# A change to a kernel

A Trainium2 kernel in raw Bass. Each change is traced through the code before it is run; then its result is given, and at the end why.

## The inputs

From the reference program:

~~~python
D_MODEL = 2048
BATCH = 1
SEQ = 256
DEPTH = 2
DEC_BATCH = 1
DEC_SEQ = 32
PAST_LEN = 512
CHUNK = 64
N_META = 16
N_A = DEPTH // 2
N_B = DEPTH - N_A
A_INNER = 2 * D_MODEL
A_HEADS = 8
A_HEAD_DIM = A_INNER // A_HEADS
CONV_W = 4
B_HEADS = 16
B_HEAD_DIM = D_MODEL // B_HEADS
B_WIDTH = B_HEADS * B_HEAD_DIM
Q_BLOCK = 128
EPS = 1e-6
kernel_name = "yoco_mlstm_fox_streaming_step"
~~~

The reference program's inputs, by name, type and shape:

~~~text
x_prompt: float32 [1, 256, 2048]
x_sample: float32 [1, 32, 2048]
cache_k: float32 [1, 512, 16, 128]
cache_v: float32 [1, 512, 16, 128]
cache_logf: float32 [1, 512, 16]
state_C: float32 [1, 1, 8, 512, 512]
state_n: float32 [1, 1, 8, 512]
state_m: float32 [1, 1, 8]
state_conv: float32 [1, 1, 3, 4096]
meta_tokens: float32 [16, 2048]
a_norm_g: float32 [1, 2048]
a_w_in: float32 [1, 2048, 8192]
a_conv_w: float32 [1, 4, 4096]
a_conv_b: float32 [1, 4096]
a_wq: float32 [1, 8, 512, 512]
a_wk: float32 [1, 8, 512, 512]
a_wv: float32 [1, 8, 512, 512]
a_w_gate: float32 [1, 12288, 16]
a_b_gate: float32 [1, 16]
a_out_g: float32 [1, 8, 512]
a_skip: float32 [1, 4096]
a_w_out: float32 [1, 4096, 2048]
kv_norm_g: float32 [2048]
w_kvf: float32 [2048, 4112]
b_f: float32 [16]
k_norm_g: float32 [16, 128]
b_norm_g: float32 [1, 2048]
b_w_in: float32 [1, 2048, 4096]
q_norm_g: float32 [1, 16, 128]
b_w_out: float32 [1, 2048, 2048]
~~~

## The kernel

This version passes the check below. Parts that the changes do not touch are left out, as marked.

~~~python
from contextlib import ExitStack
import concourse.bass as bass
from concourse import mybir
F32 = mybir.dt.float32
F32R = mybir.dt.float32r
ALU = mybir.AluOpType
ACT = mybir.ActivationFunctionType
AX = mybir.AxisListType
P = 128
D = 2048
KD = D // P
HEADS = 8
HD = 512
HT = HD // P
INNER = HEADS * HD
META, SEQ, DEC, PAST = 16, 256, 32, 512
TP = META + SEQ
T = TP + DEC
TILES = [(0, 128), (128, 128), (256, T - 256)]
TAIL = T - 256
# ... lines 21 to 23 left out
EPS = 1e-6
NEG = -1e30
SLOTS = 4
CW = 256
GRP = 4
BH = 16
GROUPS = BH // GRP
TQ = T - META
QT = [(0, 128), (128, 128), (TQ - 128, 128)]
CONV_N = XW - PAD
class Count:
    def __init__(self, a, b=0, loop=0):
        self.a, self.b, self.loop = a, b, loop
    def __add__(self, k):
        return Count(self.a + k, self.b, self.loop)
    def times(self, k):
        return Count(self.a * k, self.b * k, self.loop)
    def turn(self, n):
        assert self.b % n == 0
        return self.a % n
    def rounds(self, n):
        assert self.b % n == 0
        return Count(self.a // n, self.b // n, self.loop)
    @property
    def value(self):
        return self.loop * self.b + self.a if self.b else self.a
def wait(eng, sem, count):
    if isinstance(count, Count):
        if count.b or count.a > 0:
            eng.wait_ge(sem, count.value)
    elif count > 0:
        eng.wait_ge(sem, count)
class Own:
    def __init__(self, eng, sem, start=0):
        self.eng, self.sem, self.n = eng, sem, start
    def done(self, instruction):
        instruction.then_inc(self.sem, 1)
        self.n += 1
    def wait(self, back=0):
        self.eng.wait_ge(self.sem, self.n - back)
# ... lines 64 to 66 left out
def trunk(nc, i, o):
    whole = ExitStack()
    with whole:
        def sem(name):
            return whole.enter_context(nc.semaphore(name))
        def sb(name, shape, dt=F32, stack=whole):
            return stack.enter_context(nc.sbuf_tensor(name, shape, dt))
        acc = [whole.enter_context(nc.psum_tensor(f"acc{b}", [P, 512], F32)) for b in range(4)]
        aux = [whole.enter_context(nc.psum_tensor(f"aux{b}", [P, 512], F32)) for b in range(4)]
        ident = sb("ident", [P, P])
        ones = sb("ones", [P, P])
        xT = sb("xT", [P, KD, T])
        par = sb("par", [P, 400])
        cell = sb("cell", [1, 1])
        rstd_row = sb("rstd_row", [P, T])
# ... lines 82 to 85 left out
        SC0, GA0, GKV0, GB0, N00 = 224, 320, 336, 352, 368
# ... lines 87 to 89 left out
        used = sem("used")
        acc_free = [sem(f"acc_free{b}") for b in range(4)]
        dve_own = sem("dve_own")
        act_own = sem("act_own")
        pool_own = sem("pool_own")
        def load_chunk(sp, n, src):
            s = n.turn(SLOTS)
            wait(sp, lo_made, n + (1 - SLOTS))
            sp.dma_start(raw[:, s, :, :], src.rearrange("(k p) c -> p k c", p=P)).then_inc(landed[s], 16)
        def high_part(act, n):
            s = n.turn(SLOTS)
            wait(act, landed[s], (n.rounds(SLOTS) + 1).times(16))
            wait(act, used, n + (1 - SLOTS))
            act.activation(w_hi[:, s, :, :], raw[:, s, :, :], ACT.Copy).then_inc(hi_made, 1)
        def low_part(dve, n):
            s = n.turn(SLOTS)
# ... lines 106 to 112 stand in the diff
                u = tile + m
                b = u.turn(4)
                width = x_hi.shape[-1]
# ... lines 116 to 121 stand in the diff
                    pe.matmul(acc[b][:, 0:width], wh, x_hi[:, k0 + k, :], start=st, stop=False)
                    pe.matmul(acc[b][:, 0:width], wh, x_lo[:, k0 + k, :], start=False, stop=False)
                    mm = pe.matmul(acc[b][:, 0:width], wl, x_hi[:, k0 + k, :], start=False,
                                   stop=last and k == 3)
            mm.then_inc(used, 1)
# ... lines 127 to 129 left out
        xg_hi = sb("xg_hi", [P, KD, T], F32R, ph)
        xg_lo = sb("xg_lo", [P, KD, T], F32R, ph)
        q_new = sb("q_new", [P, HEADS, HT, DEC], F32, ph)
        conv_end = sb("conv_end", [P, 2, PAD, 32], F32, ph)
        gate_sum = aux[3]
# ... lines 135 to 155 stand in the diff
            own.done(dve.tensor_tensor(t, t, v, ALU.mult))
            own.wait()
            own.done(dve.tensor_scalar(t, t, -0.5, 1.5, ALU.mult, ALU.add))
# ... lines 159 to 267 stand in the diff
        kt_in = sb("kt_in", [STRIP, 2, HD], F32, ph)
        S_in = sb("S_in", [P, 576], F32, ph)
# ... lines 270 to 276 left out
        n0 = sb("n0", [P, HT], F32, ph)
# ... lines 278 to 290 left out
        wg = sb("wg", [P, 12, 40], F32, p1)
# ... lines 292 to 316 left out
        row = {name: sb(f"row_{name}", [HEADS, T], F32, pg) for name in
               ("ig", "g", "abs", "e", "l", "lf", "F", "u", "M")}
# ... lines 319 to 356 left out
        LAST = HEADS - 1
# ... lines 358 to 387 left out
        def state_turns(ahead, chunk, event, head0):
# ... lines 389 to 420 left out
                side(END_OUT, j, Count(LAST))
            for n, j, tile in last_out_steps:
# ... lines 423 to 428 stand in the diff
                    col = h.times(HD) + CW * (j // 4)
                    src = i["a_w_in"][0, 512 * (j % 4):512 * (j % 4 + 1), bass.ds(col.value, CW)]
                    load_chunk(sp, n, src)
                def qkv_load(n, h, j):
                    w = (i["a_wq"], i["a_wk"], i["a_wv"])[j // 2]
                    src = w[0].rearrange("h r c -> (h r) c")[bass.ds(h.times(HD).value, HD),
                                                             CW * (j % 2):CW * (j % 2 + 1)]
                    load_chunk(sp, n, src)
                def z_load(n, h, j):
                    col = h.times(HD) + (INNER + CW * (j // 4))
# ... lines 439 to 446 stand in the diff
                            xm_load(n, h + 1, j)
                        else:
# ... lines 449 to 467 left out
            def _(act):
# ... lines 469 to 488 left out
                def take_qkv(h, n, j, tile):
                    for m in range(2):
                        u = tile + m
                        src = acc[u.turn(4)]
                        wait(act, used, n + 1)
                        d = 2 * (j % 2) + m
                        dst = (q_T, k_T, v_T)[(j - 8) // 2]
                        if dst is q_T:
                            act.activation(q_new[:, h.value, d, :], src[:, TP:T], ACT.Copy)
                        act.activation(dst[:, d, :], src[:, 0:T], ACT.Copy,
                                       scale=HD ** -0.5 if dst is k_T else 1.0).then_inc(acc_free[u.turn(4)], 1)
                def turn(h, first=False):
                    for n, j, tile in mix_steps(h):
# ... lines 502 to 504 left out
                        if 4 <= j < 7 and not first:
# ... lines 506 to 515 stand in the diff
                h = Count(LAST)
                for n, j, tile in last_z[:4]:
                    high_part(act, n + 2)
# ... lines 519 to 524 left out
                def rows_1():
                    act.wait_ge(g_dve, 1)
                    act.activation(row["e"][:, :], row["abs"][:, :], ACT.Exp, scale=-1.0).then_inc(g_act, 1)
# ... lines 528 to 628 left out
                def head0(j):
                    if j == 0:
# ... lines 631 to 633 left out
                        act.dma_start(a_row[:, :, :], a_dram.unsqueeze(0).to_broadcast([P, HEADS, DEC])).then_inc(g_decay, 16)
                        high_values(Count(0))
                        high_tails(Count(0))
# ... lines 637 to 650 stand in the diff
                        u = tile + (m - m0)
                        wait(dve, used, n + 1)
                        dve.tensor_tensor(xm[:, m, PAD:PAD + TP], acc[u.turn(4)][:, 0:TP], rstd_row[:, 0:TP], ALU.mult)
# ... lines 654 to 657 left out
                    state = par[:, SC0:SC0 + 96].rearrange("p (j m) -> p m j", m=32)
# ... lines 659 to 689 left out
                def gate_weights(h):
# ... lines 691 to 693 left out
                    dve.tensor_copy(wg[:, :, 32:40], wg_in[:, :, 8:16]).then_inc(wg_ready, 1)
                def take_pairs(h):
# ... lines 696 to 700 left out
                    dve.tensor_copy(S_st[0:TAIL, 480:528], aux[1][0:TAIL, T - P:T - P + TAIL])\
                       .then_inc(post_free[1], 1)
# ... lines 703 to 708 stand in the diff
                            convolve(h + 1, j - 8)
                        if j == 2 and not first:
                            gate_weights(h + -1)
                        if j == 3:
                            take_xm(h + 1, 0, n, tile)
                        if j == 4 and not first:
# ... lines 715 to 728 stand in the diff
                def take_z(n, m0, tile):
                    for m in (m0, m0 + 1):
                        u = tile + (m - m0)
                        wait(dve, used, n + 1)
# ... lines 733 to 971 left out
            def _(pe):
# ... lines 973 to 1000 left out
                def x_products(n, j, tile):
                    products(pe, n, tile, xg_hi, xg_lo, 4 * (j % 4), j % 4 == 0, j % 4 == 3)
                def qkv_products(h, n, j, tile):
                    wait(pe, qkv_ready, (h + 1).times(HT))
                    x = (xc_hi, xc_lo) if j < 12 else (xm_hi, xm_lo)
                    products(pe, n, tile, *x, 0, True, True)
                def turn(h, first=False):
                    for n, j, tile in mix_steps(h):
                        if 4 <= j < 8 and not first:
                            post(h + -1, (2 * j - 8, 2 * j - 7))
                        if j < 8:
# ... lines 1012 to 1022 stand in the diff
                for n, j, tile in last_z[:4]:
                    post(Count(LAST - 1), (2 * j, 2 * j + 1))
                    x_products(n, j, tile)
# ... lines 1026 to 1119 left out
                def chunk(kind, h, n, j, tile):
                    if kind == "z":
                        x_products(n, j, tile)
                    else:
                        wait(pe, hz_ready, (h + 1).times(HT))
# ... lines 1125 to 1128 left out
                state_turns(lambda n: None, chunk, event, head0)
# ... lines 1130 to 1136 stand in the diff
                        pool.dma_start(wg_in[:, 4 * g:4 * g + 4, :], gate_rows[g, h.value]).then_inc(wg_landed, 16)
                def store_pairs(h):
# ... lines 1139 to 1142 left out
                    for s, r0 in enumerate((0, 16)):
                        pool.dma_start(tail_dram[h.value, :, s, :], S_st[r0:r0 + 32, 480:528]).then_inc(pair_stored, 16)
# ... lines 1145 to 1156 left out
                def masks():
# ... lines 1158 to 1170 left out
                    pool.affine_select(out=mask[0:32, SS0:SS0 + TAIL], in_=mask[0:32, SS0:SS0 + TAIL], compare_op=ALU.is_ge,
                                       fill=NEG, base=-16, pattern=[[1, TAIL]], channel_multiplier=-1).then_inc(g_mask, 1)
                    pool.wait_ge(g_mask, 9)
                    pool.memset(mask[0:32, SP0 + 16:SP0 + TAIL], NEG).then_inc(g_mask, 1)
                    pool.wait_ge(g_mask, 10)
                def turn(h, first=False):
# ... lines 1177 to 1180 left out
                    wait(pool, qkv_ready, h.times(HT) + HT)
                    settled(own, cell[:, :])
                    pool.dma_start(s_dram[h.value], skipped[:, :, :]).then_inc(skip_stored, 16)
                    if not first:
# ... lines 1185 to 1190 stand in the diff
                for k in range(1, LAST):
# ... lines 1192 to 1354 left out
            def _(sp):
                for j in range(SLOTS, 16):
                    kv_chunk_load(sp, Count(C_OUT + j), Count(0), j)
                for k in range(1, GROUPS):
                    g = Count(k)
                    for n, j, _ in steps(g):
                        kv_chunk_load(sp, n, g, j)
                for j in range(SLOTS):
                    fox_load(sp, Count(C_FOX + j), "Q", 0, j)
                for b in range(3):
                    sp.wait_ge(t_free[b], 3 * GROUPS)
                store_values(sp, Count(GROUPS - 1), last_out)
# ... lines 1367 to 1472 left out
                def inverse_rms():
                    act.wait_ge(v_made, 1)
                    act.activation(ntmp[:, 1, :], ntmp[:, 0, :], ACT.Ln).then_inc(n_ln, 1)
                    act.wait_ge(n_ln, 1)
                    act.activation(rstd_row[:, :], ntmp[:, 1, :], ACT.Exp, scale=-0.5).then_inc(n_exp, 1)
# ... lines 1478 to 1482 left out
                def squares(k0):
                    for k in range(k0, k0 + 4):
                        if k >= 2:
                            act.wait_ge(x_sum, k - 1)
                        act.activation(sq[:, k % 2, :], xT[:, k, :], ACT.Square).then_inc(x_sq, 1)
                def high_x(k0):
                    for k in range(k0, k0 + 4):
                        act.activation(xk_hi[:, k, :], xT[:, k, :], ACT.Copy,
                                       scale=par[:, GKV0 + k:GKV0 + k + 1]).then_inc(xk_hi_made, 1)
# ... lines 1492 to 1504 left out
                def step(ins):
                    own.done(ins)
                    own.wait()
# ... lines 1508 to 1579 left out
                    step(dve.tensor_copy(r["low"], aux[3][32:32 + BH, 0:T]))
# ... lines 1581 to 1603 left out
                def low_x(k0):
                    for k in range(k0, k0 + 4):
                        dve.wait_ge(xk_hi_made, k + 1)
                        dve.scalar_tensor_tensor(xk_lo[:, k, :], xT[:, k, :], par[:, GKV0 + k:GKV0 + k + 1],
                                                 xk_hi[:, k, :].bitcast(F32), ALU.mult, ALU.subtract).then_inc(xk_lo_made, 1)
# ... lines 1609 to 1699 left out
        LAST_G = GROUPS - 1
        WA, WB, WZ = META + P, TP, TAIL
        CA, CB, BW = 0, WA, 160
# ... lines 1703 to 1716 left out
        Pf, Ps = sb("Pf", [P, 640], F32, p4), sb("Ps", [P, 640], F32, p4)
        mx, nm, sm, rc = (sb(n, [P, 2], F32, p4) for n in ("mx", "nm", "sm", "rc"))
        mxs, sms = sb("mxs", [P, 4], F32, p4), sb("sms", [P, 4], F32, p4)
        PT, PT2 = sb("PT", [P, 512], F32, p4), sb("PT2", [P, GRP, BW], F32, p4)
        PTs = sb("PTs", [P, 4, P], F32, p4)
        zg = sb("zg", [P, GRP, TQ], F32, p4)
        oz_hi, oz_lo = sb("oz_hi", [P, GRP, TQ], F32R, p4), sb("oz_lo", [P, GRP, TQ], F32R, p4)
# ... lines 1724 to 1728 left out
        (xb_hi_made, xb_lo_made, F_high, F_low, f_set, sel_made, kc_landed, kt_landed, v_landed, gq_landed,
         q_squared, q_var, q_ln, q_exp, q_final, max_ready, probs_ready, max_new, probs_new, zg_made, oz_hi_made,
         oz_ready, use_ready, y_stored) = (sem("a_" + n) for n in (
             "xb_hi_made", "xb_lo_made", "F_high", "F_low", "set", "sel_made", "kc_landed", "kt_landed",
# ... lines 1733 to 1741 stand in the diff
        order, at = [], A_FOX
        def add(kind, g):
            global_at = at
            for j in range(8):
                tile = global_at + (2 * j if kind == "OUT" else 2 * (j // 4))
                order.append((Count(C_FOX + len(order)), kind, g, j, Count(tile), []))
            return global_at + (16 if kind == "OUT" else 4)
        at = add("Q", 0)
# ... lines 1750 to 1763 stand in the diff
        at = add("OUT", LAST_G)
        for k, slot in enumerate(order[first:]):
            slot[5].extend((LAST_G, e) for e in Y_OUT.get(k, "").split())
        assert len(order) == 24 * GROUPS
        USE, uses = {}, 0
        TILE = {(kind, g): tile.a for _, kind, g, j, tile, _ in order if j == 0}
# ... lines 1770 to 1776 stand in the diff
            eng.wait_ge(use_free[u % 4], u // 4 + 1)
        def written(eng, u):
            eng.wait_ge(use_ready, u + 1)
        with nc.Block() as block:
            @block.sync
            def _(sp):
                for n, kind, g, j, _, _ in order[SLOTS:]:
                    fox_load(sp, n, kind, g, j)
                for c in range(4):
                    cut = slice(c * 512, (c + 1) * 512)
                    for t, dst in enumerate((o["y_prompt"][0, 0:P, cut], o["y_prompt"][0, P:256, cut],
                                             o["y_sample"][0, :, cut])):
                        freed(sp, use(LAST_G, f"y{c}", t))
                        src = y_tok[:, t, cut] if t < 2 else y_tok[P - DEC:P, t, cut]
                        sp.dma_start(dst, src).then_inc(y_stored, 16)
                sp.wait_ge(y_stored, 16 * 12)
# ... lines 1793 to 1831 left out
            def _(act):
# ... lines 1833 to 1857 left out
                def exps(g, x):
# ... lines 1859 to 1862 left out
                    act.activation(Pf[:, 256:256 + WB], ab[:, CB:CB + WB], ACT.Exp, bias=nm[:, 1:2],
                                   accum_out=sm[:, 1:2]).then_inc(use_free[u % 4], 1)
                def exps_new(g):
                    u = use(g, "Y")
                    act.wait_ge(max_new, g + 1)
                    act.activation(Ps[:, 0:PAST], aux[u % 4][:, 0:PAST], ACT.Exp, bias=mxs[:, 3:4],
                                   accum_out=sms[:, 0:1]).then_inc(use_free[u % 4], 1)
                    act.activation(Ps[:, PAST:PAST + WZ], aux[(u + 1) % 4][:, 0:WZ], ACT.Exp, bias=mxs[:, 3:4],
                                   accum_out=sms[:, 1:2]).then_inc(use_free[(u + 1) % 4], 1)
                def take_probs(g, x):
                    u = use(g, f"T{x}")
# ... lines 1874 to 1888 stand in the diff
                        wait(act, acc_free[b], z_tile.rounds(4) + 1)
                    act.activation(zg[:, :, :], zg[:, :, :], ACT.Silu).then_inc(zg_made, 1)
                def high_oz(g, m):
                    freed(act, use(g, f"O{m}"))
                    hi = oe_hi if g == LAST_G else oz_hi
                    act.activation(hi[:, m, :], zg[:, m, :], ACT.Copy).then_inc(oz_hi_made, 1)
                def take_y(c):
                    for t in (0, 2):
                        u = use(LAST_G, f"y{c}", t)
                        written(act, u)
                        act.activation(y_tok[:, t, c * 512:(c + 1) * 512], aux[u % 4][:, :],
                                       ACT.Copy).then_inc(use_free[u % 4], 1)
# ... lines 1901 to 1921 left out
                def high_x(k0):
                    for k in range(k0, k0 + 4):
                        act.activation(xb_hi[:, k, :], xT[:, k, META:T], ACT.Copy,
                                       scale=par[:, GB0 + k:GB0 + k + 1]).then_inc(xb_hi_made, 1)
# ... lines 1926 to 1943 left out
                def step(ins):
                    own.done(ins)
                    own.wait()
# ... lines 1947 to 2058 left out
                def low_x(k0):
                    for k in range(k0, k0 + 4):
                        dve.wait_ge(xb_hi_made, k + 1)
                        dve.scalar_tensor_tensor(xb_lo[:, k, :], xT[:, k, META:T], par[:, GB0 + k:GB0 + k + 1],
                                                 xb_hi[:, k, :].bitcast(F32), ALU.mult, ALU.subtract).then_inc(xb_lo_made, 1)
# ... lines 2064 to 2094 left out
            def _(pe):
                def free_bank(u):
                    if u >= 4:
                        freed(pe, u - 4)
                    return aux[u % 4]
# ... lines 2100 to 2134 left out
                def scores_new(g):
# ... lines 2136 to 2144 left out
                    mm.then_inc(use_ready, 1)
                    bank = free_bank(u + 1)
# ... lines 2147 to 2151 left out
                    mm.then_inc(use_ready, 1)
                def turn_probs(g, x):
                    u = use(g, f"T{x}")
                    pe.wait_ge(probs_ready, GRP * g + x + 1)
                    bank = free_bank(u)
# ... lines 2157 to 2178 stand in the diff
                    pe.matmul(bank[:, 0:256], v_all[:, 1, d], PT[:, 256:512], start=False, stop=True)
# ... lines 2180 to 2182 left out
                    pe.matmul(bank[:, P:TQ], v_all[:, 2, d], PT2[:, x, :], start=False, stop=True,
                              skip_group_check=True).then_inc(use_ready, 1)
                def turn_y(c):
                    tile = TILE["OUT", LAST_G] + 4 * c
                    for u in range(tile, tile + 4):
                        pe.wait_ge(acc_free[u % 4], u // 4 + 1)
                    for t, (t0, _) in enumerate(QT):
                        bank = free_bank(use(LAST_G, f"y{c}", t))
# ... lines 2191 to 2213 left out
                for n, kind, g, j, tile, events in order:
# ... lines 2215 to 2223 stand in the diff
                        event(*e)
def kernel(**inputs):
# ... lines 2226 to 2230 left out
    ins = {name: nc.dram_tensor(f"in_{name}", arrays[f"in_{name}"].shape, F32, kind="ExternalInput").ap()
# ... lines 2232 to 2247 left out
~~~

## The check

Each version is built for the chip and then run in the instruction-level simulator with its race detector on. The run must end, and the outputs must be finite and agree with the reference within bounds. A version can fail by a data race, a semaphore race, a deadlock, NaN or inf, wrong values, a read of memory that it has not written, or a refusal by the build. The simulator fills memory that was never written with NaN and refuses most reads of bytes that still belong to an earlier tile.

## Change 1, to the kernel above

~~~diff
--- before.py
+++ after.py
@@ -106,7 +106,7 @@
             wait(dve, hi_made, n + 1)
             dve.tensor_tensor(w_lo[:, s, :, :], raw[:, s, :, :], w_hi[:, s, :, :].bitcast(F32),
                               ALU.subtract).then_inc(lo_made, 1)
-        def products(pe, n, tile, x_hi, x_lo, k0, first, last):
+        def products(pe, n, tile, x_hi, x_lo, k0, first, last, ready=None):
             s = n.turn(SLOTS)
             wait(pe, lo_made, n + 1)
             for m in range(2):
@@ -116,6 +116,8 @@
                 if first:
                     wait(pe, acc_free[b], u.rounds(4))
                 for k in range(4):
+                    if ready and not m:
+                        ready(k)
                     wh = w_hi[:, s, k, m * P:(m + 1) * P]
                     wl = w_lo[:, s, k, m * P:(m + 1) * P]
                     st = first and k == 0
@@ -135,21 +137,14 @@
         U_COL, EM_COL, WP_COL, WS_COL = 0, 32, 64, 96
         STRIP = 96
         SP0, SS0 = 480, 528
-        p0 = ExitStack()
-        x_tok = sb("x_tok", [P, 3, D], F32, p0)
-        sq_junk = sb("sq_junk", [P, D], F32, p0)
-        rows = sb("rows", [P, 4, P], F32, p0)
-        small = sb("small", [P, 8, 3], F32, p0)
-        diag = sb("diag", [P, 3, P], F32, p0)
-        p0.close()
-        x_in, par_in = sem("x_in"), sem("par_in")
+        x_in = [sem(f"x_in{b}") for b in range(3)]
+        gain_in, par_in = sem("gain_in"), sem("par_in")
         id_zero, id_set = sem("id_zero"), sem("id_set")
         turned, taken = sem("turned"), sem("taken")
         par_turned, par_taken = sem("par_turned"), sem("par_taken")
-        x_hi_made = sem("x_hi_made")
-        ss_ready, mean_ready, ln_ready = sem("ss_ready"), sem("mean_ready"), sem("ln_ready")
-        diag_ready, bcast_ready = sem("diag_ready"), sem("bcast_ready")
-        prep_done = sem("prep_done")
+        x_hi_made, x_lo_made = sem("x_hi_made"), sem("x_lo_made")
+        rms_dve, rms_act = sem("rms_dve"), sem("rms_act")
+        bcast_ready = sem("bcast_ready")
         def newton(dve, own, y, v, t):
             own.done(dve.tensor_tensor(t, y, y, ALU.mult))
             own.wait()
@@ -159,109 +154,16 @@
             own.wait()
             own.done(dve.tensor_tensor(y, y, t, ALU.mult))
             own.wait()
-        with nc.Block() as block:
-            @block.sync
-            def _(sp):
-                for j in range(SLOTS):
-                    load_chunk(sp, Count(j), i["a_w_in"][0, 512 * j:512 * (j + 1), 0:CW])
-            @block.scalar
-            def _(act):
-                act.dma_start(x_tok[0:META, 0, :], i["meta_tokens"]).then_inc(x_in, 16)
-                act.dma_start(x_tok[META:P, 0, :], i["x_prompt"][0, 0:112, :]).then_inc(x_in, 16)
-                act.dma_start(x_tok[:, 1, :], i["x_prompt"][0, 112:240, :]).then_inc(x_in, 16)
-                act.dma_start(x_tok[0:16, 2, :], i["x_prompt"][0, 240:256, :]).then_inc(x_in, 16)
-                act.dma_start(x_tok[16:TAIL, 2, :], i["x_sample"][0]).then_inc(x_in, 16)
-                own = Own(act, act_own)
-                act.wait_ge(x_in, 80)
-                act.wait_ge(prep_done, 1)
-                for t, (_, n) in enumerate(TILES):
-                    own.done(act.activation(sq_junk[0:n, :], x_tok[0:n, t, :], ACT.Square,
-                                            accum_out=small[0:n, 0, t:t + 1]))
-                    own.wait()
-                act.activation(small[:, 1, :], small[:, 0, :], ACT.Copy, scale=1.0 / D).then_inc(ss_ready, 1)
-                act.wait_ge(mean_ready, 1)
-                own.done(act.activation(small[:, 3, :], small[:, 2, :], ACT.Ln))
-                own.wait()
-                act.activation(small[:, 4, :], small[:, 3, :], ACT.Exp, scale=-0.5).then_inc(ln_ready, 1)
-                act.wait_ge(par_taken, 1)
-                for k in range(KD):
-                    act.wait_ge(taken, k + 1)
-                    act.activation(xg_hi[:, k, :], xT[:, k, :], ACT.Copy,
-                                   scale=par[:, GA0 + k:GA0 + k + 1]).then_inc(x_hi_made, 1)
-            @block.gpsimd
-            def _(pool):
-                for r, (name, src) in enumerate([
-                        ("conv_w", i["a_conv_w"][0].rearrange("j (m p) -> j m p", p=P)),
-                        ("conv_b", i["a_conv_b"].rearrange("a (m p) -> (a m) p", p=P)),
-                        ("skip", i["a_skip"].rearrange("a (m p) -> (a m) p", p=P)),
-                        ("out_g", i["a_out_g"][0].rearrange("h (m p) -> h m p", p=P)),
-                        ("state", i["state_conv"][0, 0].rearrange("j (m p) -> j m p", p=P)),
-                        ("a_norm", i["a_norm_g"].rearrange("a (m p) -> (a m) p", p=P)),
-                        ("kv_norm", i["kv_norm_g"].rearrange("(m p) -> m p", p=P)),
-                        ("b_norm", i["b_norm_g"].rearrange("a (m p) -> (a m) p", p=P)),
-                        ("n0", i["state_n"][0, 0].rearrange("h (m p) -> h m p", p=P))]):
-                    tile, row, count = [(0, 0, 128), (1, 0, 32), (1, 32, 32), (1, 64, 32), (2, 0, 96),
-                                        (3, 0, 16), (3, 16, 16), (3, 32, 16), (3, 48, 32)][r]
-                    if len(src.shape) == 3:
-                        src = src.rearrange("a b c -> (a b) c")
-                    pool.dma_start(rows[row:row + count, tile, :], src).then_inc(par_in, 16)
-                pool.memset(cell[:, :], 0.0).then_inc(pool_own, 1)
-                pool.memset(ident[:, :], 0.0).then_inc(id_zero, 1)
-                pool.wait_ge(id_zero, 1)
-                pool.affine_select(out=ident[:, :], in_=ident[:, :], compare_op=ALU.not_equal, fill=1.0,
-                                   base=0, pattern=[[-1, P]], channel_multiplier=1).then_inc(id_set, 1)
-            @block.tensor
-            def _(pe):
-                pe.wait_ge(id_set, 1)
-                pe.wait_ge(x_in, 80)
-                for k in range(KD):
-                    if k >= 4:
-                        pe.wait_ge(taken, k - 3)
-                    for t, (t0, n) in enumerate(TILES):
-                        mm = pe.transpose(acc[k % 4][:, t0:t0 + n], x_tok[0:n, t, k * P:(k + 1) * P],
-                                          ident[0:n, 0:n])
-                    mm.then_inc(turned, 1)
-                    if k == 1:
-                        pe.wait_ge(par_in, 16 * 9)
-                        for r, (c0, n) in enumerate([(0, 128), (128, 96), (224, 96), (320, 80)]):
-                            mm = pe.transpose(aux[0][:, c0:c0 + n], rows[0:n, r, :], ident[0:n, 0:n])
-                        mm.then_inc(par_turned, 1)
-                pe.wait_ge(diag_ready, 1)
-                for t, (t0, n) in enumerate(TILES):
-                    mm = pe.matmul(aux[1][:, t0:t0 + n], ones[0:n, :], diag[0:n, t, 0:n], start=True, stop=True)
-                mm.then_inc(bcast_ready, 1)
-            @block.vector
-            def _(dve):
-                own = Own(dve, dve_own)
-                dve.memset(small[:, :, :], 1.0).then_inc(prep_done, 1)
-                own.done(dve.memset(ones[:, :], 1.0))
-                def low(k):
-                    dve.wait_ge(x_hi_made, k + 1)
-                    dve.scalar_tensor_tensor(xg_lo[:, k, :], xT[:, k, :], par[:, GA0 + k:GA0 + k + 1],
-                                             xg_hi[:, k, :].bitcast(F32), ALU.mult, ALU.subtract)
-                for k in range(KD):
-                    dve.wait_ge(turned, k + 1)
-                    dve.tensor_copy(xT[:, k, :], acc[k % 4][:, 0:T]).then_inc(taken, 1)
-                    if k == 1:
-                        dve.wait_ge(par_turned, 1)
-                        dve.tensor_copy(par[:, :], aux[0][:, 0:400]).then_inc(par_taken, 1)
-                dve.wait_ge(ss_ready, 1)
-                dve.tensor_scalar(small[:, 2, :], small[:, 1, :], EPS, None, ALU.add).then_inc(mean_ready, 1)
-                dve.wait_ge(par_taken, 1)
-                dve.wait_ge(ln_ready, 1)
-                dve.wait_ge(mean_ready, 1)
-                newton(dve, own, small[:, 4, :], small[:, 2, :], small[:, 5, :])
-                dve.wait_ge(id_set, 1)
-                for t, (_, n) in enumerate(TILES):
-                    ins = dve.tensor_scalar(diag[0:n, t, :], ident[0:n, :], small[0:n, 4, t:t + 1], None, ALU.mult)
-                ins.then_inc(diag_ready, 1)
-                dve.wait_ge(taken, KD)
-                for k in range(KD):
-                    low(k)
-                dve.wait_ge(bcast_ready, 1)
-                own.done(dve.tensor_copy(rstd_row[:, :], aux[1][:, 0:T]))
-                own.wait()
-        own_dve0 = 1 + 4 + 1
+        START = (0, 4, 1, 5, 2, 6, 3, 7)
+        TURN0, BESIDE0 = range(0, 6), {0: range(6, 9), 1: range(9, 12), 2: range(12, 14), 3: range(14, 16)}
+        p0 = ExitStack()
+        x_tok = sb("x_tok", [P, 3, D], F32, p0)
+        pad3 = sb("pad3", [P, 8810], F32, p0)
+        sq_junk = sb("sq_junk", [P, D], F32, p0)
+        rows = sb("rows", [P, 5, P], F32, p0)
+        small = sb("small", [P, 8, 3], F32, p0)
+        diag = sb("diag", [P, 3, P], F32, p0)
+        p0.close()
         mask = sb("mask", [P, 576], F32, ph)
         zs = sb("zs", [P, HT, T], F32, ph)
         k_in, v_in = sb("k_in", [P, 2, HD], F32R, ph), sb("v_in", [P, 2, HD], F32R, ph)
@@ -423,6 +325,14 @@
                 ahead(n)
                 chunk("o", Count(LAST), n, j, tile)
         with nc.Block() as block:
+            PARAMS = [("kv_norm", i["kv_norm_g"].rearrange("(m p) -> m p", p=P), 3, 0, 16),
+                      ("b_norm", i["b_norm_g"].rearrange("a (m p) -> (a m) p", p=P), 3, 16, 16),
+                      ("n0", i["state_n"][0, 0].rearrange("h (m p) -> (h m) p", p=P), 3, 32, 32),
+                      ("conv_w", i["a_conv_w"][0].rearrange("j (m p) -> (j m) p", p=P), 0, 0, 128),
+                      ("conv_b", i["a_conv_b"].rearrange("a (m p) -> (a m) p", p=P), 1, 0, 32),
+                      ("skip", i["a_skip"].rearrange("a (m p) -> (a m) p", p=P), 1, 32, 32),
+                      ("out_g", i["a_out_g"][0].rearrange("h (m p) -> (h m) p", p=P), 1, 64, 32),
+                      ("state", i["state_conv"][0, 0].rearrange("j (m p) -> (j m) p", p=P), 2, 0, 96)]
             @block.sync
             def _(sp):
                 def xm_load(n, h, j):
@@ -439,8 +349,11 @@
                     load_chunk(sp, n, i["a_w_in"][0, 512 * (j % 4):512 * (j % 4 + 1), bass.ds(col.value, CW)])
                 def out_load(n, h, j):
                     load_chunk(sp, n, i["a_w_out"][0, bass.ds(h.times(HD).value, HD), CW * j:CW * (j + 1)])
-                for j in range(SLOTS, 8):
-                    xm_load(Count(j), Count(0), j)
+                sp.dma_start(rows[0:16, 4, :], i["a_norm_g"].rearrange("a (m p) -> (a m) p", p=P)).then_inc(gain_in, 16)
+                for n, j in enumerate(START):
+                    if n == 1:
+                        sp.wait_ge(x_in[0], 80)
+                    xm_load(Count(n), Count(0), j)
                 def turn(h):
                     for n, j, _ in mix_steps(h):
                         if j < 8:
@@ -506,10 +419,52 @@
                             by_token(h + -1, (2 * j - 6, 2 * j - 5))
                         if j >= 8:
                             take_qkv(h, n, j, tile)
+                for b, part in enumerate((slice(0, D // 4), slice(D // 4, D // 2), slice(D // 2, D))):
+                    for dst, src in ((x_tok[:, 1, part], i["x_prompt"][0, 112:240, part]),
+                                     (x_tok[META:P, 0, part], i["x_prompt"][0, 0:112, part]),
+                                     (x_tok[0:META, 0, part], i["meta_tokens"][:, part]),
+                                     (x_tok[0:16, 2, part], i["x_prompt"][0, 240:256, part]),
+                                     (x_tok[16:TAIL, 2, part], i["x_sample"][0][:, part])):
+                        act.dma_start(dst, src).then_inc(x_in[b], 16)
+                act.wait_ge(rms_dve, 1)
+                act.activation(sq_junk[:, 0:2], ones[:, 0:2], ACT.Copy)
+                own = Own(act, act_own)
+                def high_x(ks):
+                    for k in ks:
+                        act.wait_ge(taken, k + 1)
+                        act.activation(xg_hi[:, k, :], xT[:, k, :], ACT.Copy,
+                                       scale=par[:, GA0 + k:GA0 + k + 1]).then_inc(x_hi_made, 1)
+                def squares(t):
+                    n = TILES[t][1]
+                    if t == 0:
+                        for b in range(3):
+                            act.wait_ge(x_in[b], 80)
+                    else:
+                        own.wait()
+                    own.done(act.activation(sq_junk[0:n, :], x_tok[0:n, t, :], ACT.Square,
+                                            accum_out=small[0:n, 0, t:t + 1]))
+                def mean_squares():
+                    own.wait()
+                    act.activation(small[:, 1, :], small[:, 0, :], ACT.Copy, scale=1.0 / D).then_inc(rms_act, 1)
+                def inverse_rms():
+                    act.wait_ge(rms_dve, 2)
+                    own.done(act.activation(small[:, 3, :], small[:, 2, :], ACT.Ln))
+                    own.wait()
+                    act.activation(small[:, 4, :], small[:, 3, :], ACT.Exp, scale=-0.5).then_inc(rms_act, 1)
                 high_part(act, Count(0))
+                act.wait_ge(par_taken, 1)
+                high_x(range(0, 4))
+                high_x(range(4, 6))
                 high_part(act, Count(1))
-                for j in range(8):
-                    high_part(act, Count(j + 2))
+                for n in range(8):
+                    high_part(act, Count(n + 2))
+                    high_x(BESIDE0.get(n, ()))
+                    if n in (1, 2, 3):
+                        squares(n - 1)
+                    if n == 3:
+                        mean_squares()
+                    if n == 4:
+                        inverse_rms()
                 turn(Count(0), first=True)
                 for k in range(1, LAST):
                     turn(Count(k))
@@ -637,14 +592,42 @@
                 state_turns(ahead, lambda kind, h, n, j, tile: None, event, head0)
             @block.vector
             def _(dve):
-                own = Own(dve, dve_own, own_dve0)
-                own.wait()
+                own = Own(dve, dve_own)
                 def step(ins):
                     own.done(ins)
                     own.wait()
-                dve.memset(S_in[:, 0:40], 0.0)
+                own.done(dve.memset(ones[:, :], 1.0))
+                dve.memset(small[:, :, :], 1.0).then_inc(rms_dve, 1)
                 dve.memset(wg[:, :, :], 0.0)
                 dve.memset(xm[:, :, 0:PAD], 0.0).then_inc(mix_set, 1)
+                def take_x(k):
+                    dve.wait_ge(turned, k + 1)
+                    dve.tensor_copy(xT[:, k, :], aux[k % 3][:, 0:T]).then_inc(taken, 1)
+                def low_x(k):
+                    dve.wait_ge(x_hi_made, k + 1)
+                    dve.wait_ge(taken, k + 1)
+                    dve.scalar_tensor_tensor(xg_lo[:, k, :], xT[:, k, :], par[:, GA0 + k:GA0 + k + 1],
+                                             xg_hi[:, k, :].bitcast(F32), ALU.mult, ALU.subtract).then_inc(x_lo_made, 1)
+                def parts_of(ks):
+                    for k in ks:
+                        take_x(k)
+                        if k > ks[0]:
+                            low_x(k - 1)
+                    low_x(ks[-1])
+                def mean_eps():
+                    dve.wait_ge(rms_act, 1)
+                    dve.tensor_scalar(small[:, 2, :], small[:, 1, :], EPS, None, ALU.add).then_inc(rms_dve, 1)
+                def diagonals():
+                    dve.wait_ge(rms_act, 2)
+                    dve.wait_ge(rms_dve, 2)
+                    dve.wait_ge(id_set, 1)
+                    newton(dve, own, small[:, 4, :], small[:, 2, :], small[:, 5, :])
+                    for t, (_, n) in enumerate(TILES):
+                        ins = dve.tensor_scalar(diag[0:n, t, :], ident[0:n, :], small[0:n, 4, t:t + 1], None, ALU.mult)
+                    ins.then_inc(rms_dve, 1)
+                def rstd_by_row():
+                    dve.wait_ge(bcast_ready, 1)
+                    step(dve.tensor_copy(rstd_row[:, :], aux[0][:, 0:T]))
                 def take_xm(h, m0, n, tile):
                     wait(dve, qkv_ready, h.times(HT) + (m0 - 2))
                     for m in (m0, m0 + 1):
@@ -703,6 +686,8 @@
                 def turn(h, first=False):
                     for n, j, tile in mix_steps(h):
                         low_part(dve, n + 2)
+                        if first and j < HT:
+                            convolve(h, j)
                         if 2 <= j < 6:
                             finish(h, j - 2)
                         if 8 <= j < 12:
@@ -715,14 +700,29 @@
                             take_pairs(h + -1)
                         if j == 7:
                             take_xm(h + 1, 2, n, tile)
+                dve.wait_ge(par_turned, 1)
+                dve.tensor_copy(par[:, GA0:GA0 + 16], aux[3][:, 320:336]).then_inc(par_taken, 1)
+                dve.wait_ge(par_taken, 1)
                 low_part(dve, Count(0))
+                parts_of(range(0, 4))
+                parts_of(range(4, 6))
                 low_part(dve, Count(1))
-                for j in range(8):
-                    low_part(dve, Count(j + 2))
-                    if j in (3, 7):
-                        take_xm(Count(0), 2 * (j // 4), Count(j), Count(2 * (j // 4)))
-                for m in range(HT):
-                    convolve(Count(0), m)
+                for n in range(8):
+                    low_part(dve, Count(n + 2))
+                    if n in BESIDE0:
+                        parts_of(BESIDE0[n])
+                    if n == 4:
+                        mean_eps()
+                    if n == 5:
+                        diagonals()
+                        dve.wait_ge(par_turned, 2)
+                        dve.tensor_copy(par[:, 0:320], aux[1][:, 0:320])
+                        own.done(dve.tensor_copy(par[:, 336:400], aux[1][:, 336:400]))
+                        own.wait()
+                    if n == 6:
+                        rstd_by_row()
+                    if n > 5:
+                        take_xm(Count(0), 2 * (n - 6), Count(n), Count(2 * (n - 6)))
                 turn(Count(0), first=True)
                 for k in range(1, LAST):
                     turn(Count(k))
@@ -1012,11 +1012,46 @@
                             x_products(n, j, tile)
                         else:
                             qkv_products(h, n, j, tile)
+                def turn_x(ks):
+                    for k in ks:
+                        if k == 0:
+                            pe.wait_ge(x_in[0], 80)
+                        if k == KD // 4:
+                            pe.wait_ge(x_in[1], 80)
+                        if k == KD // 2:
+                            pe.wait_ge(x_in[2], 80)
+                        if k >= 3:
+                            pe.wait_ge(taken, k - 2)
+                        for t, (t0, n) in enumerate(TILES):
+                            mm = pe.transpose(aux[k % 3][:, t0:t0 + n], x_tok[0:n, t, k * P:(k + 1) * P],
+                                              ident[0:n, 0:n])
+                        mm.then_inc(turned, 1)
+                pe.wait_ge(id_set, 1)
+                pe.wait_ge(gain_in, 16)
+                pe.transpose(aux[3][:, 320:336], rows[0:16, 4, :], ident[0:16, 0:16]).then_inc(par_turned, 1)
+                turn_x(TURN0)
                 pe.wait_ge(mix_set, 1)
-                pe.matmul(gate_sum[0:40, 0:T], S_in[:, 0:40], xT[:, 0, :], start=True, stop=False,
+                pe.wait_ge(par_taken, 1)
+                pe.matmul(gate_sum[0:40, 0:T], wg[:, 0, :], xT[:, 0, :], start=True, stop=False,
                           skip_group_check=True)
-                for j in range(8):
-                    x_products(Count(j), j, Count(2 * (j // 4)))
+                for n, j in enumerate(START):
+                    if n < 2:
+                        pe.wait_ge(x_lo_made, 4)
+                    else:
+                        pe.wait_ge(x_lo_made, 4 * (j % 4 + 1))
+                    x_products(Count(n), j, Count(2 * (j // 4)))
+                    turn_x(BESIDE0.get(n, ()))
+                    if n == 4:
+                        pe.wait_ge(par_in, 16 * 8)
+                        pe.wait_ge(taken, KD)
+                        for r, (c0, m) in enumerate([(0, 128), (128, 96), (224, 96), (336, 64)]):
+                            mm = pe.transpose(aux[1][:, c0:c0 + m], rows[0:m, r, :], ident[0:m, 0:m])
+                        mm.then_inc(par_turned, 1)
+                    if n == 5:
+                        pe.wait_ge(rms_dve, 3)
+                        for t, (t0, m) in enumerate(TILES):
+                            mm = pe.matmul(aux[0][:, t0:t0 + m], ones[0:m, :], diag[0:m, t, 0:m], start=True, stop=True)
+                        mm.then_inc(bcast_ready, 1)
                 turn(Count(0), first=True)
                 for k in range(1, LAST):
                     turn(Count(k))
@@ -1130,7 +1165,14 @@
                 pe.wait_ge(n_taken, HEADS)
             @block.gpsimd
             def _(pool):
+                pool.memset(ident[:, :], 0.0).then_inc(id_zero, 1)
+                pool.wait_ge(id_zero, 1)
+                pool.affine_select(out=ident[:, :], in_=ident[:, :], compare_op=ALU.not_equal, fill=1.0,
+                                   base=0, pattern=[[-1, P]], channel_multiplier=1).then_inc(id_set, 1)
                 gate_rows = i["a_w_gate"][0].rearrange("(g h k p) c -> g h p k c", g=3, k=HT, p=P)
+                for _, src, t, r0, n in PARAMS:
+                    pool.dma_start(rows[r0:r0 + n, t, :], src).then_inc(par_in, 16)
+                pool.memset(cell[:, :], 0.0).then_inc(pool_own, 1)
                 own = Own(pool, pool_own, 1)
                 def gates_in(h):
                     for g in range(3):
@@ -1185,6 +1227,8 @@
                         store_pairs(h + -1)
                         store_tokens(h + -1)
                 gates_in(Count(0))
+                pool.wait_ge(taken, KD)
+                pool.wait_ge(rms_act, 1)
                 small_in()
                 masks()
                 turn(Count(0), first=True)
@@ -1733,9 +1777,13 @@
              "v_landed", "gq_landed", "q_squared", "q_var", "q_ln", "q_exp", "q_final", "max_ready",
              "probs_ready", "max_new", "probs_new", "zg_made", "oz_hi_made", "oz_ready", "use_ready", "y_stored"))
         use_free = [sem(f"use_free{b}") for b in range(4)]
-        BESIDE = {0: "q", 1: "r n K0 K1", 2: "f K2 K3", 3: "b", 4: "X0 Y", 5: "E0 EY", 6: "N0 NY X1",
-                  7: "T0 E1 TY", 8: "z O0 N1 X2", 9: "T1 E2", 10: "O1 N2 X3", 11: "T2 E3", 12: "O2 N3", 13: "T3",
-                  14: "O3"}
+        ATTEND = {5: "X0 Y", 6: "E0 EY", 7: "N0 NY X1", 8: "T0 TY E1 z", 9: "O0 N1 X2", 10: "T1 E2", 11: "O1 N2 X3",
+                  12: "T2 E3", 13: "O2 N3", 14: "T3", 15: "O3"}
+        QUERIES = {0: "q", 1: "r n K0 K1", 2: "f K2 K3", 4: "b"}
+        BESIDE = {0: {**QUERIES, **ATTEND}, 1: {**QUERIES, **ATTEND, 16: "q", 17: "r n", 18: "f", 20: "b"},
+                  2: {1: "K0 K1", 2: "K2 K3", **ATTEND, 16: "q", 17: "r n", 18: "f", 20: "b"},
+                  3: {1: "K0 K1", 2: "K2 K3", **{k - 1: e for k, e in ATTEND.items()}}}
+        BESIDE[3][7], BESIDE[3][8] = "T0 TY E1", "z O0 N1 X2"
         PARTS_NEXT = {0: "H0 H1", 1: "H2 H3"}
         PARTS_LAST = {9: "H0", 11: "H1", 13: "H2", 15: "H3"}
         Y_OUT = {2: "y0", 4: "y1", 6: "y2", 7: "y3"}
@@ -1750,14 +1798,15 @@
         for g in range(GROUPS):
             first = len(order)
             at = add("Z", g)
+            if g < LAST_G:
+                at = add("Q", g + 1)
             if g:
                 at = add("OUT", g - 1)
-            if g < LAST_G:
-                at = add("Q", g + 1)
             for k, slot in enumerate(order[first:]):
                 if g:
                     slot[5].extend((g - 1, e) for e in PARTS_NEXT.get(k, "").split())
-                slot[5].extend((g, e) for e in BESIDE.get(k, "").split())
+                for e in BESIDE[g].get(k, "").split():
+                    slot[5].append((g + 1 if k > 15 else g, e))
                 if g == LAST_G:
                     slot[5].extend((g, e) for e in PARTS_LAST.get(k, "").split())
         first = len(order)
@@ -1770,7 +1819,7 @@
         for *_, events in order:
             for g, e in events:
                 USE[g, e] = uses
-                uses += {"q": 3, "b": 3, "K": 1, "X": 1, "Y": 2, "T": 2, "O": 1, "y": 3}.get(e[0], 0)
+                uses += {"q": 3, "b": 3, "K": 1, "X": 1, "Y": 2, "T": 2 if e != "TY" else 1, "O": 1, "y": 3}.get(e[0], 0)
         def use(g, e, k=0):
             return USE[g, e] + k
         def freed(eng, u):
@@ -1874,15 +1923,15 @@
                     written(act, u)
                     act.activation(PT[:, :], aux[u % 4][:, :], ACT.Copy).then_inc(use_free[u % 4], 1)
                     written(act, u + 1)
+                    if x == 0:
+                        act.activation(PT2[:, :, P:BW], aux[(u + 1) % 4][:, P:2 * P].rearrange("p (x c) -> p x c", c=DEC),
+                                       ACT.Copy)
                     act.activation(PT2[:, x, 0:P], aux[(u + 1) % 4][:, 0:P], ACT.Copy).then_inc(use_free[(u + 1) % 4], 1)
                 def take_probs_new(g):
                     u = use(g, "TY")
                     written(act, u)
                     act.activation(PTs[:, :, :], aux[u % 4][:, :].rearrange("p (s c) -> p s c", c=P),
                                    ACT.Copy).then_inc(use_free[u % 4], 1)
-                    written(act, u + 1)
-                    act.activation(PT2[:, :, P:BW], aux[(u + 1) % 4][:, 0:P].rearrange("p (x c) -> p x c", c=DEC),
-                                   ACT.Copy).then_inc(use_free[(u + 1) % 4], 1)
                 def silu_z(g):
                     z_tile = Count(TILE["Z", g])
                     for b in range(4):
@@ -2157,22 +2206,23 @@
                     for c, k in enumerate((0, 2, 1, 3)):
                         mm = pe.transpose(bank[:, c * P:(c + 1) * P], Pf[:, k * P:(k + 1) * P], ident[:, :])
                     mm.then_inc(use_ready, 1)
-                    pe.transpose(free_bank(u + 1)[:, 0:P], Pf[:, 4 * P:5 * P], ident[:, :]).then_inc(use_ready, 1)
+                    bank = free_bank(u + 1)
+                    mm = pe.transpose(bank[:, 0:P], Pf[:, 4 * P:5 * P], ident[:, :])
+                    if x == 0:
+                        pe.wait_ge(probs_new, g + 1)
+                        mm = pe.transpose(bank[:, P:2 * P], Ps[:, PAST:PAST + P], ident[:, :])
+                    mm.then_inc(use_ready, 1)
                 def turn_probs_new(g):
-                    u = use(g, "TY")
-                    pe.wait_ge(probs_new, g + 1)
-                    bank = free_bank(u)
+                    bank = free_bank(use(g, "TY"))
                     for s in range(4):
                         mm = pe.transpose(bank[:, s * P:(s + 1) * P], Ps[:, s * P:(s + 1) * P], ident[:, :])
                     mm.then_inc(use_ready, 1)
-                    pe.transpose(free_bank(u + 1)[:, 0:P], Ps[:, PAST:PAST + P], ident[:, :]).then_inc(use_ready, 1)
                 def outputs(g, x):
                     for t in range(2):
                         freed(pe, use(g, f"T{x}", t))
                     if x == 0:
                         pe.wait_ge(v_landed, 48 * (g + 1))
-                        for t in range(2):
-                            freed(pe, use(g, "TY", t))
+                        freed(pe, use(g, "TY"))
                     bank = free_bank(use(g, f"O{x}"))
                     d = slice(x * P, (x + 1) * P)
                     pe.matmul(bank[:, 0:256], v_all[:, 0, d], PT[:, 0:256], start=True, stop=False)
@@ -2215,9 +2265,8 @@
                     if (kind, g) == ("Q", 0) and j < 4:
                         pe.wait_ge(xb_lo_made, 4 * (j + 1))
                     if kind == "OUT":
-                        pe.wait_ge(oz_ready, GRP * (g + 1))
                         hi, lo = (oe_hi, oe_lo) if g == LAST_G else (oz_hi, oz_lo)
-                        products(pe, n, tile, hi, lo, 0, True, True)
+                        products(pe, n, tile, hi, lo, 0, True, True, lambda k: pe.wait_ge(oz_ready, GRP * g + k + 1))
                     else:
                         products(pe, n, tile, xb_hi, xb_lo, 4 * (j % 4), j % 4 == 0, j % 4 == 3)
                     for e in events:
~~~

### Trace

1. The hunks in order.
 - `products` gains `ready`, called per k when m is 0.
 - The first block (x load, transposes, rms) is removed. `x_in` becomes three semaphores, and `rms_dve`, `rms_act`, `x_lo_made` and `gain_in` are new.
 - `p0` is reallocated with `pad3`, and `rows` grows to five tiles.
 - SP, ACT, DVE, PE and Pool of the mix block take over the start work: aux[0..2] for x, aux[3] for the gain, aux[1] for parameters, aux[0] for the broadcast.
 - The convolutions of head 0 move into `turn`.
 - The fox block gets a new slot order (Z, Q next, OUT previous) and new event tables. TY has one use. The new-token transpose goes into T0's second bank. OUT waits `oz_ready` per k.

2. Chunk order. START gives n=0..7 as j=0,4,1,5,2,6,3,7. SP loads chunk j as number n and PE multiplies with `Count(2 * (j // 4))`. Tile 0 (acc 0,1) therefore gets n=0,2,4,6 and tile 2 (acc 2,3) gets n=1,3,5,7. The groups alternate, but in different banks. `take_xm` at n=6 reads m 0,1 from tile 0 after used 7, and at n=7 reads tile 2 after used 8. Both are then complete.

3. Does PE see xg_hi and xg_lo? n<2 waits `x_lo_made` 4. n=2,3 (j=1,5) wait 8, n=4,5 wait 12, n=6,7 wait 16. Each `low_x` waits `x_hi_made` k+1, so hi is covered too. In `parts_of(range(0,4))` `low_x(k)` also waits `taken` k+1, which closes the read of DVE's own fresh xT.

4. Is there a cycle at the start?
 - PE turns k=0..5, then n=0 needs lo 4 and `lo_made` 1. DVE does `low_part(0)`, k 0..5, then `low_part(1)`; ACT does chunk 0, k 0..5, chunk 1. They match.
 - PE turns 6..8 after n=0, 9..11 after n=1, 12,13 after n=2, 14,15 after n=3. n=2 needs lo 8, which is k=7, already turned.
 - ACT at n=3 asks for used 2 and taken 16. PE's n=3 asks for `lo_made` 4, which DVE gives at its n=1, so k=15 gets turned.
 - `mean_squares` gives `rms_act` 1. DVE's `mean_eps` at n=4 follows `low_part(6)`, whose `hi_made` 7 precedes ACT's `inverse_rms`. `diagonals` at n=5 gives `rms_dve` 3, and PE asks for that after product 5, which needs `lo_made` 6 and `x_lo_made` 12. `par_turned` 2 comes from PE after n=4. No cycle.

5. PSUM. k writes aux[k % 3] after `taken` k-2: k=3 asks for 1, k=15 asks for 13. aux[1] is reused after `taken` KD. aux[0], last used by k=15, is reused under the same wait. aux[3] holds the gain in columns 320:336. The zeroing matmul into `gate_sum` waits `par_taken`, so DVE has read the gain from that bank; clearing that bank's bits hurts nothing. Parameter columns are 0..128, 128..224, 224..320 and 336..400, matching 16+16+32 rows in tile 3 and N00=368.

6. The zero weights are now `wg[:, 0, :]`, [128,40]. `wg` is cleared by DVE before the xm memset that raises `mix_set`, and PE waits for that. xT[:, 0] is finished because k=5 waited `taken` 3. The removed S_in memset has its replacement here. The first `gate_weights` comes in turn 1, long after DVE has waited on `used` from later PE products.

7. sq_junk: the early Copy carries no increment and `squares(0)` has no `own.wait`. Is the overwrite ordered? `squares(0)` follows `high_x(9..11)`, which waits `taken` 12. Those transposes follow product 0, which waits `lo_made` 1, hence `hi_made` 1, raised by ACT after the Copy. Closed by that chain. ACT's count is three squares plus Ln, 4 as before.

8. Overlays. `p0` is closed, so mask, zs, k_in and so on lie on x_tok, and a block boundary no longer separates them. Pool waits `taken` KD (PE's reads done) and `rms_act` 1 (ACT's squares done) before `small_in` and `masks`. sq_junk, rows and diag lie past the 35,240-byte pad. DVE has passed `par_turned` 2 and `bcast_ready` before `take_xm`. `wg`, `wg_in` and `xm` are written earlier. Their offsets depend on left-out allocations, so whether they sit in the pad is not printed.

9. Convolutions at j=0..3 of turn 0. `finish(h, j-2)` at j=2..5 needs m=0..3, convolved at j=0..3, so each is at least two slots earlier. `take_xm(1, 0)` at j=3 asks for `qkv_ready` 2. ACT's matching lines are left out.

10. Fox order. Slots: g=0 has 16 (Z, Q1); g=1,2 have 24 (Z, Q, OUT); g=3 has 16 (Z, OUT 2). Total with Q0 and the last OUT: 8+16+24+24+16+8 = 96 = 24*4. Keys 16..20 occur only where 24 slots exist, and `g + 1` there names groups 2 and 3, whose tables omit `q`. Each group gets every event once. For g=3 the shift leaves keys 4..14; z moves to 8, O3 is at 14 and H3 at 15.

11. T0 and TY. NY (slot 7) precedes T0 (slot 8). PE writes columns P:2P of T0's second bank after `probs_new`. ACT copies [128,4,32] and then the 0:P part, whose increment frees the bank. O0 waits `freed` on T0 t=0,1 and on TY. PT2's earlier readers, outputs(g-1), precede T0 on PE. Uses and increments both drop by one, so `use_free` stays consistent.

12. `ready(k)` waits GRP*g+k+1 before x_hi[:, k] and x_lo[:, k]. m=1 follows on the same queue. OUT(g) comes after H0..H3 of g. Closed for the reads.

13. The reverse hazard: does H0(g-1) at slot 0 of g overwrite oz_hi while OUT(g-2), now in slots 16..23 just before, still reads it? `high_oz` waits only for O's bank. `high_part` for chunk N+2 gives used N-1, one chunk short of OUT's last; a lead of three, or an ACT take of that OUT chunk, gives N. Those lines of ACT's loop are left out. The low half is on DVE with its own order. Open, not shown as failing.

14. A second tight place: X3 sits at slot 11, where half of Q(1) may be taken. Whether the take writes the buffer that X reads is not printed. Q(1) beside the attention of group 0 existed before, with X3 at slot 10.

15. The printed start sequence has complete waits, and the event counts add up. The riskiest new access is the oz_hi rewrite of step 13, followed by the overlays of step 8, which close for mask and inputs by `pool.wait_ge(taken, KD)` and `pool.wait_ge(rms_act, 1)`. No printed line leads to a failure, so a pass is forecast; if one comes, a data race is likeliest.

Verdict before the run: it passes the check (chance of passing: 66 in 100).

### Result

The version failed with a data race.

~~~text
RaceCondition: Single-core race (core 0)
WRITE(oz_hi) without proper synchronization with prior op READ(oz_hi) which is PE instruction #10053, but this WRITE is only synchronized with PE instructions through #10038.
Prior Instruction I-19884 :  PE Matmult out=[dt.float32@acc3_set:[[512, 128], [1, 288]]] in=[dt.float32r@oz_hi_set:[[1152, 128], [1, 288]], dt.float32r@w_lo_set+3200:[[4096, 128], [1, 128]]] start_tensor_calc=False stop_tensor_calc=False tile_size=(128, 128) tile_position=(0, 0) 
Current Instruction I-17059 : ACT Activation wait:S[use_free2]>=12 out=[dt.float32r@oz_hi_set:[[1152, 128], [1, 288]]] in=[dt.float32@zg_set:[[1152, 128], [1, 288]], 0, 1, 0] func=ActivationFunctionType.Copy  update:S[a_oz_hi_made]++1
~~~

## Trying a fix

Step 13 found it. The `oz_hi` write is `high_oz` on ACT; PE #10053 is the product with k=0, m=1, fifteenth of a 24-matmul OUT chunk, and #10038 ends the preceding chunk. ACT must wait for `used` past the previous group's last OUT chunk.

~~~diff
--- before.py
+++ after.py
@@ -1817,4 +1817,5 @@
         USE, uses = {}, 0
         TILE = {(kind, g): tile.a for _, kind, g, j, tile, _ in order if j == 0}
+        OUT_USED = {g: n + 1 for n, kind, g, j, _, _ in order if kind == "OUT" and j == 7}
         for *_, events in order:
             for g, e in events:
@@ -1939,4 +1940,6 @@
                     act.activation(zg[:, :, :], zg[:, :, :], ACT.Silu).then_inc(zg_made, 1)
                 def high_oz(g, m):
+                    if 0 < g < LAST_G:
+                        wait(act, used, OUT_USED[g - 1])
                     freed(act, use(g, f"O{m}"))
                     hi = oe_hi if g == LAST_G else oz_hi
~~~

The wait counts the last matmul of OUT(g-1), so every PE read of both halves precedes the ACT write. The DVE write of `oz_lo` likely follows through `oz_hi_made`, since it needs the high part. A deadlock would need that OUT chunk to depend on later ACT work; its operands and banks should come from earlier slots. No space is added. A second race in the reordered fox block, hidden by the first, is the larger risk. Chance of passing: 77 in 100.

The patched version passed the check.

The run confirms that ordering H0 behind the last OUT chunk clears the race; it does not test the `oz_lo` guess alone, which leans on left-out DVE lines, and the patched version was not run on a chip. The patch cures the fault and keeps the new slot order. The rewrite can no longer overlap that chunk; a second buffer pair by group parity would allow it, for more space, and was not tried.

## Why change 1 failed

A buffer may be rewritten only after its last reader has finished, whichever engine reads. The Trainium skill's architecture page calls unsynchronised engine access to the same memory a real hazard, so wrong OUT operands are possible on a chip, depending on timing.

Before the change, eight Q chunks stood between OUT and H0 in groups 1 and 2, so the `used` waits in `high_part` had covered OUT by then. `high_oz` itself waits only for the O bank.

The trace in hindsight. Step 13 found the exact hazard, including the count "one chunk short of OUT's last", then left it "Open, not shown as failing". Step 15 turned that into a pass, though no printed line covers the missing chunk.

The printed code favoured the opposite reading. The O bank's last matmul precedes OUT in PE's order, so its release says nothing of OUT's reads, and the diff removed the distance without adding a wait. With the lead of two printed in ACT's other loops, `high_part` at slot 0, chunk N, reaches chunk N+2 and waits `used` N-1, while OUT's last chunk needs N.

Step 12's `ready(k)` orders only PE's read after the write, not the next write after the read. Step 14's worry names no proven fault; that order stays in the patched version, which passes. The other counts recheck: 96 slots, `use` totals down one per group, and the sq_junk chain of step 7. Step 10's numbers also hold, but its "whose tables omit `q`" is inexact: `BESIDE[2]` holds a `q` at key 16, which goes to group 3; what it omits is a `q` for its own group.

To carry over. When a reorder moves a buffer's reader next to its next rewriter, count the chunks left between them against the rewriter's own waits; where those waits no longer cover the last read, the rewrite needs one that does, directly or through a chain.
